# A change to a kernel

A Trainium2 kernel in raw Bass. Each change is traced through the code before it is run; then its result is given, and at the end why.

## The inputs

From the reference program:

~~~python
D_MODEL = 1024
BATCH = 1
SEQ = 128
DEPTH = 2
DEC_BATCH = 1
DEC_SEQ = 512
PAST_LEN = 128
GRID_W = 64
HEAD_DIM = 64
ROPE_BASE = 10000.0
Q_BLOCK = 128
NORM_EPS = 1e-6
NEG_INF = -1e30
DA_HEADS = 4
DA_QK = 32
DA_V = 2 * DA_QK
NA_HEADS = 4
NA_WIN_R = 8
NA_WIN_C = 16
NA_QCOLS = 16
NA_KCOLS = 2 * NA_WIN_C
SW_HEADS = 4
SW_KV_HEADS = 2
SW_WINDOW = 128
SW_BLOCK = SW_WINDOW
MLA_HEADS = 4
MLA_Q_RANK = 256
MLA_KV_RANK = 128
MLA_NOPE = 64
MLA_ROPE = 32
MLA_V = 64
N_BRANCH = 4
BRANCH_WIDTH = D_MODEL // 4
N_EXPERTS = 16
EC_CAPACITY = 2
D_EXPERT = 1024
IN_SIZES = (
    DA_HEADS * 2 * DA_QK, DA_HEADS * 2 * DA_QK, DA_HEADS * DA_V,
    NA_HEADS * HEAD_DIM, NA_HEADS * HEAD_DIM, NA_HEADS * HEAD_DIM,
    SW_HEADS * HEAD_DIM, SW_KV_HEADS * HEAD_DIM, SW_KV_HEADS * HEAD_DIM,
    MLA_Q_RANK, MLA_KV_RANK, MLA_ROPE,
)
IN_DIM = sum(IN_SIZES)
kernel_name = "hybrid_diffusion_prefix_step"
~~~

The reference program's inputs, by name, type and shape:

~~~text
x_prompt: float32 [1, 128, 1024]
x_sample: float32 [1, 512, 1024]
cache_diff_k: float32 [1, 2, 128, 4, 64]
cache_diff_v: float32 [1, 2, 128, 4, 64]
cache_na_k: float32 [1, 2, 128, 4, 64]
cache_na_v: float32 [1, 2, 128, 4, 64]
cache_swa_k: float32 [1, 2, 128, 2, 64]
cache_swa_v: float32 [1, 2, 128, 2, 64]
cache_mla_ckv: float32 [1, 2, 128, 128]
cache_mla_kpe: float32 [1, 2, 128, 32]
c: float32 [1, 1024]
c_ctx: float32 [1024]
w_mod: float32 [2, 1024, 6144]
b_mod: float32 [2, 6144]
g_norm1: float32 [2, 1024]
g_norm2: float32 [2, 1024]
w_in: float32 [2, 1024, 2464]
da_lambda: float32 [2, 4, 32]
da_subln: float32 [2, 64]
na_rpb: float32 [2, 4, 15, 31]
sw_sink: float32 [2, 4]
mla_q_norm: float32 [2, 256]
mla_w_uq: float32 [2, 256, 384]
mla_kv_norm: float32 [2, 128]
mla_w_ukv: float32 [2, 128, 512]
w_gate: float32 [2, 1024, 4096]
w_branch: float32 [2, 4, 256, 1024]
w_out: float32 [2, 1024, 1024]
w_router: float32 [2, 1024, 16]
w_e_gate: float32 [2, 16, 1024, 1024]
w_e_up: float32 [2, 16, 1024, 1024]
w_e_down: float32 [2, 16, 1024, 1024]
g_final: float32 [1024]
~~~

## The kernel

This version passes the check below. Parts that the changes do not touch are left out, as marked.

~~~python
import math
from contextlib import ExitStack
import numpy as np
import concourse.bass as bass
from concourse import mybir
F32 = mybir.dt.float32
F32R = mybir.dt.float32r
U32 = mybir.dt.uint32
ALU = mybir.AluOpType
ACT = mybir.ActivationFunctionType
AX = mybir.AxisListType
D, L, P = 1024, 2, 128
NS, NP = 512, 128
T = (NS + NP) // P
TS = NS // P
KD = D // P
GRID_W, HEADS, HD, DQK = 64, 4, 64, 32
NOPE, ROPE_D = 64, 32
DM_ = NOPE + ROPE_D
QR, KVR = 256, 128
NE, DE, CAP_S, CAP_P = 16, 1024, 64, 16
CAP = CAP_S + CAP_P
EPS = 1e-6
IN_DIM = 2464
NEG = -1e30
LAM_INIT = [0.8 - 0.6 * math.exp(-0.3 * l) for l in range(L)]
NW = 512
KC = 2
NQ = KD // KC
RING = 8
HIGH = 4
# ... lines 32 to 47 stand in the diff
CH_GATE0 = 2 * NQ
LOOPED = NE // 2 - 1
CH_LAYER = CH_DENSE + NE * CH_EXP
N_CHUNKS = CH_MOD + L * CH_LAYER
W_IN = {"D": (2048, 416), "Aq": (0, 256), "Akv": (256, 512), "Bq": (768, 256), "Bkv": (1024, 512), "C": (1536, 512)}
GATES = [("D", 0), ("D", 1), ("A", 0), ("A", 1), ("B", 0), ("B", 1), ("C", 0), ("C", 1)]
BR_NO = {"A": 0, "B": 1, "C": 2, "D": 3}
STREAM = [("W", "D"), ("W", "Aq"), ("W", "Akv"), ("W", "Bq"), ("W", "Bkv"), ("G", 0), ("B", 0), ("G", 1), ("B", 1), ("W", "C"),
          ("G", 2), ("B", 2), ("G", 3), ("B", 3), ("G", 4), ("B", 4), ("G", 5), ("B", 5), ("G", 6), ("B", 6), ("G", 7), ("B", 7)]
CHUNKS_IN = {pc: 1 if pc[0] == "B" else NQ for pc in STREAM}
CHUNK0 = {pc: sum(CHUNKS_IN[x] for x in STREAM[:i]) for i, pc in enumerate(STREAM)}
CH_OUT = CH_DENSE - 2 * NQ
NEXT_W = W_IN["D"][1]
BLOCKS = [("D", 0), ("D", 1), ("D", 2), ("D", 3), ("A", 0), ("A", 1), ("B", 0), ("B", 1), ("C", 0), ("C", 1)]
def plan_units():
    units, passes = [], 0
    for bi, (br, b) in enumerate(BLOCKS):
        order = [(hh, m) for hh in range(1 if br == "D" else 2) for m in range(T)]
# ... lines 66 to 86 left out
UNITS, N_PASS = plan_units()
N_UNIT = len(UNITS)
UNIT_OF = {p: i for i, u in enumerate(UNITS) for p in u["passes"]}
FIRST_UNIT = {bi: min(i for i, u in enumerate(UNITS) if u["bi"] == bi) for bi in range(len(BLOCKS))}
# ... lines 91 to 113 left out
def segments(u):
# ... lines 115 to 118 left out
    for k0, n in runs:
        a, w = k0 * P, n * P
        while w:
            s = min(w, NW - col % NW)
# ... lines 123 to 127 left out
def plan_steps():
    at = [[[], [], []] for _ in range(N_UNIT + 2)]
    def spread(items, s0, s1):
        weight = [W_IN[pc[1]][1] if pc[0] == "W" else NW for _, pc, _, _ in items]
# ... lines 132 to 159 left out
def plan_uses():
    order = [x for name in ("D", "Aq", "Akv") for x in parts(("W", name))] + [("prep", 0, g) for g in range(4)]
    order += [x for step in AT for slot in step for x in slot] + TAIL
    use, freed, full, at, before, last, open_at = {}, {}, {}, {}, {}, [None, None], None
    n, turned = {"act": 0, "dve": 0, "full": 0}, {}
    for x in order:
# ... lines 166 to 171 left out
        if x[:3] not in use:
            r = use[x[:3]] = len(use)
            at[r] = 1 - at[r - 1] if open_at is None and r else (1 - open_at if r else 0)
            before[r], last[at[r]] = last[at[r]], r
# ... lines 176 to 207 left out
def width_of(g):
# ... lines 209 to 212 left out
                return W_IN[pc[1]][1]
    return NW
def plan_ring():
    slot, fills, free, hslot, hfree = [], [], [], [], []
    count, last, hlast = [0] * RING_E, [None] * RING_E, [None] * HIGH_E
    for g in range(N_CHUNKS):
        e = (g - CH_MOD) % CH_LAYER - CH_DENSE if g >= CH_MOD else -1
        a, h = (SLOT_E[e % RING_E], e % HIGH_E) if e >= 0 else (g % RING, g % HIGH)
        count[a] += 1
        slot.append(a)
        fills.append(count[a])
        free.append(None if last[a] is None else last[a] + 1)
        hslot.append(h)
        hfree.append(None if hlast[h] is None else hlast[h] + 1)
        last[a] = hlast[h] = g
    return slot, fills, free, hslot, hfree
SLOT, FILLS, SLOT_FREE, HSLOT, HIGH_FREE = plan_ring()
# ... lines 230 to 236 stand in the diff
            count[name] = count.get(name, 0) + 1
            slot.append(name)
            fills.append(count[name])
            free.append(None if name not in last else last[name] + 1)
            last[name] = len(slot) - 1
    return slot, fills, free, sorted(count)
LATER_SLOT, LATER_FILLS, LATER_FREE, LATER_NAMES = plan_later()
def hybrid_step(nc, x_prompt, x_sample, cache_diff_k, cache_diff_v, cache_na_k, cache_na_v, cache_swa_k,
                cache_swa_v, cache_mla_ckv, cache_mla_kpe, c, c_ctx, w_mod, b_mod, g_norm1, g_norm2, w_in,
                da_lambda, da_subln, na_rpb, sw_sink, mla_q_norm, mla_w_uq, mla_kv_norm, mla_w_ukv, w_gate,
                w_branch, w_out, w_router, w_e_gate, w_e_up, w_e_down, g_final,
                k_ident, k_rope, k_mask_na, k_mask_sw,
                y_prompt, y_sample, new_diff_k, new_diff_v, new_na_k, new_na_v, new_swa_k, new_swa_v,
                new_mla_ckv, new_mla_kpe):
    ctx = ExitStack()
    with ctx:
        def sb(name, shape, dt=F32):
# ... lines 254 to 259 left out
        rpb_dram = nc.dram_tensor("rpb_padded", (L, HEADS * 15, 127), F32, kind="Internal").ap()
# ... lines 261 to 263 left out
        sb("ring_mem", [P, RING * KC * NW])
        att_at = nc.sbuf_base
        att = sb("att", [P, 9952])
        ring = nc.alloc_sbuf_tensor_at("ring", [P, RING_E, KC, NW], F32, offset=(ring_at + 31) // 32 * 32)
        low = over("low", [P, RING_E, KC, NW], ring_at, 0)
        high_at = nc.sbuf_base
        sb("high_mem", [P, HIGH * KC * NW])
        high = over("high", [P, HIGH_E, KC, NW], high_at, 0)
        hT = [sb("hT_high", [P, KD, T * P], F32R), sb("hT_low", [P, KD, T * P], F32R)]
        U_at = nc.sbuf_base
        U = sb("U", [P, 7680])
        M = sb("M", [P, 5120])
# ... lines 276 to 281 left out
        xt1, xt2 = rows(att, 0, D), rows(U, 0, D)
# ... lines 283 to 293 left out
        qA, kvA, qB, kvB = rows(U, 0, 256), rows(U, 1280, 512), rows(U, 3840, 256), rows(U, 5120, 512)
        uC = rows(U, 1280, 512)
        ropeC_tmp = U[:, 0:384]
        gate1_b = U[:, 5120:7168].rearrange("p (g n) -> p g n", g=2)
        O_SRC = {"D": uD, "A": qA, "B": qB, "C": uC}
        w_uq = M[:, 0:768].rearrange("p (k n) -> p k n", k=2)
        w_ukv = M[:, 768:1280]
        kvn_b = M[:, 1280:1408]
        vmla = M[:, 1408:2944].rearrange("p (k n) -> p k n", k=6)
        ckvT = M[:, 2944:3712]
        cqT = M[:, 3712:4992].rearrange("p (k n) -> p k n", k=2)
        merged = rows(M, 0, D)
        gate2_b = M[:, 4096:5120]
        gfin_b = M[:, 0:1024]
# ... lines 308 to 312 left out
        gain_b, shift_b = [two(M, 1408), two(M, 0)], [two(oTr, 0), two(M, 2 * D)]
        wo_tmp = oTr[:, 2048:2560]
        ybuf = oTr[:, 0:2048].rearrange("p (b n) -> p b n", b=2)
        sig = rows(sigr, 0, NW)
# ... lines 317 to 322 left out
        xe = U[:, 0:2048].rearrange("p (b n) -> p b n", b=2)
        xeT = [over("xeT_high", [P, 2, KD, CAP], U_at, 2048), over("xeT_low", [P, 2, KD, CAP], U_at, 3328)]
        hid = U[:, 4608:5632]
        hidT = [over("hidT_high", [P, KD, CAP], U_at, 5632), over("hidT_low", [P, KD, CAP], U_at, 6272)]
        oA = sb("oA", [P, 2, P])
        sqs = sb("sqs", [P, QR])
        mask_sw = sb("mask_sw", [P, 2, P])
        mask_na = sb("mask_na", [P, GRID_W])
        rope = sb("rope", [P, TS, 192])
        ident = sb("ident", [P, P])
        qn_b = sb("qn_b", [P, QR])
        lam_b = sb("lam_b", [P, 128])
        sub_b = sb("sub_b", [P, HD])
        sink_b = sb("sink_b", [P, HEADS])
        rpad = sb("rpad", [HEADS * 15, 127])
        rraw = sb("rraw", [HEADS * 15, 31])
        cT = sb("cT", [P, 2, KD])
        csf = sb("csf", [P, KD, 2])
        csT = sb("csT", [P, KD, 4], F32R)
        modrow = U[0:5, 2048:4096].rearrange("p (b n) -> p b n", b=2)
        modsum = U[0:2, 4096:6144].rearrange("p (b n) -> p b n", b=2)
        g_row = U[0:2, 6144:7168]
# ... lines 345 to 353 stand in the diff
        s10, v10, r10 = st[:, 20:30], st[:, 30:40], st[:, 40:50]
        s20, v20, r20 = st[:, 50:70], st[:, 70:90], st[:, 90:110]
        mx, negm, sm = st[:, 110:118], st[:, 118:126], st[:, 126:134]
        rinv, cmap, es = st[:, 134:142], st[:, 142:146], st[:, 154:158]
        lam, neglam = st[:, 148:150], st[:, 150:151]
        lg = sb("lg", [P, T, NE])
        lgs = sb("lgs", [P, 2, T])
        gateT = sb("gateT", [CAP, NE])
        idxT = sb("idxT", [CAP, NE], U32)
        gate_c = sb("gate_c", [CAP, 2])
        idx_s = sb("idx_s", [CAP, 2, 2], U32)
        idx_g = sb("idx_g", [CAP, 2, 2], U32)
        ps = [ctx.enter_context(nc.psum_tensor(f"bank{i}", [P, 1024], F32)) for i in range(4)]
        def bank(i, a=0, b=NW):
            return ps[i // 2][:, NW * (i % 2) + a:NW * (i % 2) + b]
        const_in, table_in = sem("const_in"), sem("table_in")
        ring_full = [sem(f"ring_full{i}") for i in range(RING_E)]
# ... lines 371 to 375 left out
        mod_row, mod_sum = sem("mod_row"), sem("mod_sum")
        mod_out = [sem(f"mod_out{i}") for i in range(2)]
# ... lines 378 to 380 left out
        later_used, later_ev, later_out = sem("later_used"), sem("later_ev"), sem("later_out")
# ... lines 382 to 387 left out
        norm_tr, norm_high, norm_low = sem("norm_tr"), sem("norm_high"), sem("norm_low")
# ... lines 389 to 434 left out
        def later_bank(n, q):
            return bank(LATER_BANKS[n][q // 2], QW * (q % 2), QW * (q % 2 + 1))[32 * q:32 * q + 2, :]
# ... lines 437 to 444 left out
        def bank_use(r, a=0, b=NW):
# ... lines 446 to 470 left out
        def _(sp):
            sp.dma_start(ident[:, :], k_ident).then_inc(const_in, 16)
            with nc.allow_non_contiguous_dma("columns of small vectors"):
                sp.dma_start(cT[:, 0, :], c_ctx.rearrange("(k p) -> p k", p=P)).then_inc(const_in, 16)
                sp.dma_start(cT[:, 1, :], c[0].rearrange("(k p) -> p k", p=P)).then_inc(const_in, 16)
            def fill(g, src, width=NW):
                if SLOT_FREE[g] is not None:
                    sp.wait_ge(ring_used, SLOT_FREE[g])
                sp.dma_start(ring[:, SLOT[g], :, 0:width], src).then_inc(ring_full[SLOT[g]], 16)
            for g in range(CH_MOD):
                q, k = divmod(g, KD)
                l, s = FIRST[q]
# ... lines 483 to 486 left out
            def later_fill(c):
                n, k = divmod(c, KD)
                l, s = LATER[n]
                if k == 0:
                    r = b_at[n]
# ... lines 492 to 494 left out
                sp.dma_start(later_slot[LATER_SLOT[c]], w_mod[l, k * P:(k + 1) * P, s * D:(s + 1) * D]).then_inc(later_full[LATER_SLOT[c]], 16)
            for l in range(L):
                if l:
# ... lines 498 to 501 left out
                    for k in range(2):
                        later_fill(TURN_NO * KD + k)
                row = lambda a: a.rearrange("(a n) -> a n", a=1)
                def small_loads():
# ... lines 506 to 515 left out
                    for dst, src in small:
                        sp.dma_start(dst, src).then_inc(small_in, 16)
                    for dst, src in [
# ... lines 519 to 527 left out
                    ]:
                        sp.dma_start(dst, src).then_inc(small_in, 16)
# ... lines 530 to 532 left out
                def dense(w, n0, width=NW, chunks=NQ):
# ... lines 534 to 538 left out
                for kind, i in STREAM:
                    if kind == "W":
# ... lines 541 to 546 left out
                        if l and i == "D":
                            sp.wait_ge(ring_used, chunk_no(l, 0))
                            for k in range(2, KD):
                                later_fill(TURN_NO * KD + k)
                    elif kind == "G":
                        dense(w_gate[l], BR_NO[GATES[i][0]] * D + GATES[i][1] * NW)
                    else:
                        dense(w_branch[l, BR_NO[GATES[i][0]]], GATES[i][1] * NW, chunks=1)
                for j in range(2):
                    dense(w_out[l], j * NW)
                g0 = chunk_no(l, CH_DENSE)
                def matrix(w, n, g, i=None):
                    for k in range(KD):
                        src = w[l].rearrange("e (k p) n -> p e k n", p=P)[:, bass.ds(n, 1), k:k + 1, :]
# ... lines 561 to 566 left out
                        if i is None and SLOT[g + k] == 13:
                            sp.wait_ge(x_new, T * (l + 1))
                            sp.wait_ge(xn_ready, T * (2 * l + 2))
                            for j in range(4):
                                later_fill(GAP_FIRST[l] * KD + j)
# ... lines 572 to 574 left out
                        sp.dma_start(ring[:, SLOT[g + k], :, :].rearrange("p h n -> p (h n)"),
                                     src.rearrange("p e k n -> p (e k n)")).then_inc(ring_full[SLOT[g + k]], 16)
# ... lines 577 to 589 left out
                for j in range(4, GAP_PARTS[l][2]):
                    later_fill(GAP_FIRST[l] * KD + j)
# ... lines 592 to 594 left out
                last_two(LOOPED)
        @block.tensor
        def _(pe):
            mm, tr = nc.tensor.matmul, nc.tensor.transpose
            def split_done(g, i=None):
                pe.wait_ge(low_dve, g + 1 if i is None else i * (2 * CH_EXP) + (g + 1))
            def turn4(dst, src, done):
                for k in range(4):
                    ins = tr(dst(k), src(k), ident[:, :])
                ins.then_inc(done, 1)
            pe.wait_ge(const_in, 16 * N_CONST)
            pe.wait_ge(cs_ready, 4)
            pe.wait_ge(pair_ready, 2)
            def mod_rows(q):
                for k in range(KD):
                    g = KD * q + k
                    pe.wait_ge(low_dve, g + 1)
# ... lines 612 to 618 stand in the diff
                        if k == 0:
                            ins = mm(bank(b)[0:2, :], csT[:, k, 0:2], low[:, g % RING, h, :], start=False, stop=False, skip_group_check=True)
                    ins.then_inc(ring_used, 1)
            def mod_tail(q):
                pe.wait_ge(mod_row, q + 1)
                pe.wait_ge(bm_full[q % 2], 16 * (q // 2 + 1))
# ... lines 625 to 631 stand in the diff
                pe.wait_ge(xn_ready, t + 1)
                if m >= 2:
                    pe.wait_ge(norm_low, 2 * (t - 1))
                for half in range(2):
                    b = banks + 2 * (m % 2) + half
                    turn4(lambda k: bank(b, k * P, (k + 1) * P),
                          lambda k: xn[:, m % 2, (4 * half + k) * P:(4 * half + k + 1) * P], norm_tr)
            for q in range(N_FIRST):
                mod_rows(q)
                if q:
                    mod_tail(q - 1)
            norm_turn(0, 0, 0)
            mod_tail(N_FIRST - 1)
            pe.wait_ge(ones_set, 1)
            def later_bias(n):
                pe.wait_ge(later_b[n % 2], 16 * (n // 2 + 1))
                for q in range(4):
                    mm(later_bank(n, q), ones[b_at[n]:b_at[n] + 1, :], box[n][b_at[n]:b_at[n] + 1, q * QW:(q + 1) * QW],
                       start=True, stop=False)
            def later_chunks(l, a, b, n0):
                for j in range(a, b):
# ... lines 653 to 658 stand in the diff
                        ins = mm(later_bank(n, q), csf[:, k, :], later_slot[LATER_SLOT[c]][:, q * QW:(q + 1) * QW],
                                 start=False, stop=(k == KD - 1))
                    ins.then_inc(later_used, 1)
            for l in range(L):
                q1, q2 = 2 * l, 2 * l + 1
                if l:
                    later_bias(TURN_NO)
                    later_chunks(l, 0, KD, TURN_NO)
                    pe.wait_ge(y_ready, NE * l + 1)
                    pe.wait_ge(xe_ready, 2 * NE * l)
                def bank_free(r):
                    if BEFORE[r] is not None:
                        by, n = FREED[BEFORE[r]]
                        if by == "act":
                            pe.wait_ge(tile_act, N_USE["act"] * l + n)
                        else:
                            pe.wait_ge(tile_dve, N_USE["dve"] * l + n)
# ... lines 676 to 711 left out
                def qm(m):
# ... lines 713 to 715 left out
                    for k in range(2):
                        ins = mm(bank(4 + 2 * (m % 2), 0, HEADS * DM_), cqT[:, k, m * P:(m + 1) * P], w_uq[:, k, :], start=(k == 0), stop=(k == 1))
# ... lines 718 to 720 left out
                for m in range(T):
                    if l and m == 0:
                        pe.wait_ge(later_ev, TURN_NO + 1)
                    if m < T - 1:
                        norm_turn(q1, m + 1, 0)
                    if l == 0 and m == 0:
                        pe.wait_ge(sum_ready, N_FIRST)
# ... lines 728 to 740 left out
                for kb in range(6):
                    ins = mm(bank(kb // 2, 256 * (kb % 2), 256 * (kb % 2) + 256), ckvT[:, kb * P:(kb + 1) * P],
# ... lines 743 to 745 left out
                def prep(bi, g):
# ... lines 747 to 764 left out
                    elif br == "D":
                        a, e = (0, 512) if g == 2 else (512, 768)
                        ins = mm(bank_use(r, 0, e - a)[0:NOPE, :], w_ukv[:, 128 * b:128 * b + NOPE], ckvT[:, a:e], start=True, stop=True)
# ... lines 768 to 771 left out
                def scores(ui):
# ... lines 773 to 784 left out
                    for i, (col, a, w) in enumerate(runs):
                        for (r0, rn), p in maps:
                            ins = mm(ps[p % 2][:, col:col + w], qT[r0:r0 + rn, b, un["m"] * P:(un["m"] + 1) * P],
# ... lines 788 to 790 left out
                def turn(ui):
# ... lines 792 to 798 left out
                    for i in range(len(un["kb"])):
                        dst = bank(4, i * P, (i + 1) * P) if i < 4 else bank(6, 0, P)
                        ins = tr(dst, prob[:, un["passes"][0] % 4, i * P:(i + 1) * P], ident[:, :])
                    ins.then_inc(t_full, 1)
                def values(gi):
                    group = GROUPS[gi]
                    last, kbs = group[-1], UNITS[group[0]]["kb"]
                    pe.wait_ge(t_act, N_UNIT * l + last + 1)
                    pe.wait_ge(t_dve, TAIL_BEFORE[N_UNIT] * l + TAIL_BEFORE[last + 1])
                    if gi:
                        pe.wait_ge(o_ev, N_GROUP * l + gi)
                    for i, kb in enumerate(kbs):
                        for z, v in enumerate(group):
                            un, pT = UNITS[v], probT[:, P_SLOT[v], i * P:(i + 1) * P]
                            ins = mm(bank(6, P, 2 * P)[HD * z:HD * (z + 1), :], v_src(un, kb), pT, start=(i == 0), stop=(i == len(kbs) - 1))
# ... lines 814 to 899 left out
                part = GAP_PARTS[l]
                later_bias(GAP_FIRST[l])
# ... lines 902 to 905 left out
                later_chunks(l, part[0], part[1], GAP_FIRST[l])
# ... lines 907 to 916 left out
                later_chunks(l, part[1], part[2], GAP_FIRST[l])
# ... lines 918 to 968 left out
                pe.wait_ge(later_ev, GAP_FIRST[l] + GAP_PARTS[l][2] // KD)
# ... lines 970 to 974 left out
        def _(act):
            A = nc.scalar.activation
            called = [0]
            def split_high(g, i=None):
                if i is None:
                    act.wait_ge(ring_full[SLOT[g]], 16 * FILLS[g])
                    if HIGH_FREE[g] is not None:
                        act.wait_ge(ring_used, HIGH_FREE[g])
                else:
                    act.wait_ge(ring_full[SLOT[g]], i * (16 * LOOP_FILLS) + 16 * FILLS[g])
                    act.wait_ge(ring_used, i * (2 * CH_EXP) + HIGH_FREE[g])
                w = width_of(g)
                A(high[:, HSLOT[g], :, 0:w], ring[:, SLOT[g], :, 0:w], ACT.Copy).then_inc(high_done, 1)
            def high_part(dst, src, done):
                return A(dst, src.rearrange("p (k n) -> p k n", k=4), ACT.Copy).then_inc(done, 1)
            act.wait_ge(const_in, 16 * N_CONST)
            for g in range(2):
                A(csf[:, :, g], cT[:, g, :], ACT.Silu).then_inc(cs_ready, 1)
            act.wait_ge(cs_ready, 2)
            A(csT[:, :, 0:2], csf[:, :, :], ACT.Copy).then_inc(cs_ready, 1)
            def mod_evac(q):
                act.wait_ge(ring_used, KD * (q + 1))
# ... lines 997 to 1003 stand in the diff
                    act.wait_ge(table_called, called[0])
                called[0] += 1
                A(spare, eps, func).then_inc(table_called, 1)
            def rms(q, m):
                t = T * q + m
                if q % 2:
                    act.wait_ge(x_new, T * (q // 2) + m + 1)
                else:
                    act.wait_ge(x_in[m], 16 * (q + 1))
                if t:
                    act.wait_ge(sd_ready, t)
                A(sq, xt_of(q)[:, m, :], ACT.Square, accum_out=ss[:, m:m + 1]).then_inc(sq_done, 1)
                act.wait_ge(sq_done, t + 1)
                A(sd[:, m:m + 1], ss[:, m:m + 1], ACT.Sqrt, bias=eps, scale=1.0 / D).then_inc(sd_ready, 1)
            def norm_highs(q, m):
                t = T * q + m
                for half in range(2):
# ... lines 1021 to 1025 left out
            for q in range(N_FIRST - 1):
                for k in range(KD):
                    split_high(KD * q + k + HIGH)
                    if q == N_FIRST - 2 and k == 0:
                        call_table(ACT.Sqrt)
                    if q == N_FIRST - 2 and k in (1, 3):
# ... lines 1032 to 1035 left out
            mod_evac(N_FIRST - 1)
# ... lines 1037 to 1039 left out
            def later_out_rows(n):
                act.wait_ge(later_used, KD * (n + 1))
                if n:
                    act.wait_ge(later_out, 16 * n)
                for q in range(4):
                    ins = A(box[n][0:2, q * QW:(q + 1) * QW], later_bank(n, q), ACT.Copy)
                ins.then_inc(later_ev, 1)
            for l in range(L):
                q1, q2 = 2 * l, 2 * l + 1
                def tile_out(pc, m):
# ... lines 1050 to 1052 left out
                    if kind == "W":
# ... lines 1054 to 1056 left out
                        A({"D": uD, "Aq": qA, "Akv": kvA, "Bq": qB, "Bkv": kvB, "C": uC}[name][:, m, :], bank_use(r, 0, w),
                          ACT.Copy).then_inc(tile_act, 1)
# ... lines 1059 to 1075 left out
                def ct_out(m):
                    act.wait_ge(ct_tr, 6 * l + m + 1)
                    b = m % 4
                    at = (m + 1) * P if m < T else 0
                    if m < T:
                        A(cqT[:, :, m * P:(m + 1) * P], bank(b, 0, 2 * P).rearrange("p (k n) -> p k n", k=2), ACT.Copy)
                    A(ckvT[:, at:at + P], bank(b, 2 * P, 3 * P), ACT.Copy)
                    for z in range(2):
                        ins = A(kT[NOPE:DM_, z, at:at + P], bank(b, 3 * P, 4 * P)[NOPE:DM_, :], ACT.Copy)
                    ins.then_inc(ct_ev, 1)
                if l:
                    call_table(ACT.Sqrt)
                    rms(q1, 0)
                    later_out_rows(TURN_NO)
                for m in range(T):
                    if m + 1 < T and (l or m):
                        rms(q1, m + 1)
                    if l or m:
                        norm_highs(q1, m)
                    if l and m == 0:
# ... lines 1096 to 1102 stand in the diff
                for m in range(T):
                    dense_tile(("W", "Aq"), m)
                    if m == 1:
                        act.wait_ge(c_var, l + 1)
                        A(r10, v10, ACT.Sqrt).then_inc(c_sd, 1)
                for m in range(T):
                    ct_out(m)
                    if m == T - 1:
                        ct_out(T)
                    dense_tile(("W", "Akv"), m)
                for z in range(3):
                    act.wait_ge(vm_full, 3 * l + z + 1)
                    A(vmla[:, 2 * z:2 * z + 2, :], bank(z).rearrange("p (k n) -> p k n", k=2), ACT.Copy).then_inc(vm_ev, 1)
                act.wait_ge(lam_z, l + 1)
                A(lam, lam, ACT.Exp).then_inc(lam_e, 1)
                def prep_out(bi, g):
                    br, b = BLOCKS[bi]
# ... lines 1120 to 1123 left out
                    if g < 2:
                        rows_n = DM_ if br == "D" else P
                        ins = A(qT[0:rows_n, z, a:e], bank_use(r, 0, n)[0:rows_n, :], ACT.Copy)
                    elif br == "C":
                        A(kT[0:64, z, a:e], bank_use(r, 0, n)[64 * b:64 * b + 64, :], ACT.Copy)
                        ins = A(kT[64:128, z, a:e], bank_use(r, 0, n)[64 * b:64 * b + 64, :], ACT.Copy)
                    else:
                        rows_n = NOPE if br == "D" else P
                        ins = A(kT[0:rows_n, z, a:e], bank_use(r, 0, n)[0:rows_n, :], ACT.Copy)
                    ins.then_inc(tile_act, 1)
                def turn_o_high(br, i):
                    ms = OT_M[i]
                    dst = oT[0][:, :, ms[0] * P:(ms[-1] + 1) * P]
                    if br == "A":
                        r = USE["oT", br, i]
                        wait_full(act, l, r)
                        A(dst, bank_use(r, 0, 2 * len(ms) * P).rearrange("p (k n) -> p k n", k=2), ACT.Copy).then_inc(ot_high, 1)
# ... lines 1141 to 1147 left out
                    A(dst.rearrange("p k (m n) -> p k m n", n=P), o_turned(br, ms), ACT.Copy).then_inc(ot_high, 1)
# ... lines 1149 to 1179 left out
                for ui in range(N_UNIT + 2):
# ... lines 1181 to 1185 left out
                    if 1 <= ui <= N_UNIT:
# ... lines 1187 to 1191 left out
                        A(probT[:, P_SLOT[v], 0:w], bank(4, 0, w), ACT.Copy).then_inc(t_act, 1)
# ... lines 1193 to 1203 left out
                A(w_r2[0][:, :, :], w_r, ACT.Copy).then_inc(wr_high, 1)
                for c in range(CH_OUT, CH_OUT + NQ):
                    split_high(chunk_no(l, c) + HIGH)
                def logits_out(m):
                    act.wait_ge(lgT_full, T * l + m + 1)
                    A(affT[:, m * P:(m + 1) * P], bank(6 + m % 2, 0, P)[0:NE, :], ACT.Copy).then_inc(lgT_ev, 1)
# ... lines 1210 to 1237 left out
                def hid_high(dst, n_exp):
                    for half in range(2):
                        act.wait_ge(hid_tr, n_exp * 2 + (half + 1))
                        high_part(dst[:, 4 * half:4 * half + 4, :], bank(6 + half, 0, 4 * CAP), hidT_high)
# ... lines 1242 to 1255 left out
                    for j in range(10 * NQ):
                        g = g0 + CH_GATE0 + j
                        if j == 2:
                            rows_high(1, n_exp * 2 + 2)
                        if j == 4 * NQ:
                            for half in range(2):
                                silu(half, n_exp + 1, i * (2 * CH_EXP) + g)
                        if j == 3 * NQ + 1:
                            hid_high(hidT[0], n_exp)
                        if j == 7 * NQ + 2:
                            hid_high(xeT[0][:, 0], n_exp + 1)
                        if j < 8 * NQ:
                            split_high(g + HIGH_E, i)
                        elif l + 1 < L and j < 8 * NQ + HIGH:
                            split_high(chunk_no(l + 1, j - 8 * NQ))
                act.wait_ge(lg_full, l + 1)
                for j in range(HIGH, HIGH_E):
# ... lines 1273 to 1280 stand in the diff
                    silu(half, NE * l, g0 + CH_GATE0)
                with act.Fori(0, LOOPED) as i:
                    expert(0, i)
                    expert(1, i)
                last_two(LOOPED)
            call_table(ACT.Sqrt)
            for m in range(T):
                rms(2 * L, m)
        @block.vector
        def _(dve):
            V = nc.vector
            steps = [0]
            def then(ins):
                steps[0] += 1
                ins.then_inc(dve_step, 1)
                dve.wait_ge(dve_step, steps[0])
            def split_low(g):
# ... lines 1298 to 1301 left out
            def low_part(dst, src, top, done):
                V.tensor_tensor(dst, src.rearrange("p (k n) -> p k n", k=4), top.bitcast(F32), ALU.subtract).then_inc(done, 1)
# ... lines 1304 to 1313 left out
                cc = cos.rearrange("p (o n) -> p o n", o=1).broadcast_to([P, heads, 4 * q])
                then(V.tensor_tensor(flat, flat, cc, ALU.mult))
                return V.tensor_tensor(flat, flat, tmp.rearrange("p (h n) -> p h n", h=heads), ALU.add)
            then(V.memset(rpad[:, :], 0.0))
            dve.wait_ge(const_in, 16 * N_CONST)
            V.memset(eps, EPS).then_inc(eps_set, 1)
            V.memset(ones[:, :], 1.0).then_inc(ones_set, 1)
            dve.sem_inc(hid_ready, BUF)
            dve.sem_inc(y_ready, 1)
            V.tensor_tensor(pair_sum[:, :], ident[0:5, 0:2], ident[0:5, 2:4], ALU.add).then_inc(pair_ready, 1)
            dve.wait_ge(pair_ready, 1)
            V.tensor_scalar(pair_sum[:, :], pair_sum[:, :], ident[0:5, 4:5], None, ALU.add).then_inc(pair_ready, 1)
            dve.wait_ge(cs_ready, 3)
            V.tensor_tensor(csT[:, :, 2:4], csf[:, :, :], csT[:, :, 0:2].bitcast(F32), ALU.subtract).then_inc(cs_ready, 1)
            def mod_copy(q):
                dve.wait_ge(mod_sum, q + 1)
                if q >= 2:
                    dve.wait_ge(mod_out[q % 2], 16 * (q // 2))
# ... lines 1332 to 1338 stand in the diff
                        ins = V.tensor_copy(dst, src)
                ins.then_inc(sum_ready, 1)
            def stats(q, m, last=False):
                t = T * q + m
                xt = xt_of(q)
                dve.wait_ge(sd_ready, t + 1)
                then(V.reciprocal(rstd[:, m:m + 1], sd[:, m:m + 1]))
                if m >= 2 and not last:
                    dve.wait_ge(norm_tr, 2 * (t - 1))
                    if q % 2:
                        dve.wait_ge(xn_out[m % 2], xn_store(q // 2, m) - 16)
                if last:
                    V.scalar_tensor_tensor(out=xt[:, m, :], in0=xt[:, m, :], scalar=rstd[:, m:m + 1], in1=gfin_b,
                                           op0=ALU.mult, op1=ALU.mult).then_inc(xn_ready, 1)
                else:
                    g = 1 if m < TS else 0
                    if m in (0, TS):
                        dve.wait_ge(gain_in[1 - g], 32 * (q + 1))
# ... lines 1357 to 1367 left out
            for q in range(N_FIRST - 1):
# ... lines 1369 to 1372 left out
            for k in range(HIGH):
                split_low(CH_MOD - KD + HIGH + k)
                if k == 1:
                    mod_copy(N_FIRST - 3)
# ... lines 1377 to 1380 left out
            mod_copy(N_FIRST - 2)
            norm_lows(0, 0, 0)
            split_low(CH_MOD + 1)
            mod_copy(N_FIRST - 1)
            for g in range(CH_MOD + 2, CH_MOD + HIGH):
                split_low(g)
            for l in range(L):
# ... lines 1388 to 1426 left out
                for m in range(T):
# ... lines 1428 to 1430 left out
                    src = bank(4 + 2 * (m % 2), 0, HEADS * DM_)
                    dst = uD[:, m, 0:HEADS * DM_]
                    if m == T - 1:
                        V.tensor_copy(dst, src).then_inc(qm_ready, 1)
                        continue
                    then(V.tensor_copy(dst, src))
                    X = dst.rearrange("p (h n) -> p h n", h=HEADS)[:, :, NOPE:DM_].rearrange("p h (a j q) -> p h a j q", a=2, j=2)
# ... lines 1438 to 1486 left out
                def gate_mul(j, m):
# ... lines 1488 to 1490 left out
                    dst = merged[:, m, j % 2 * NW:(j % 2 + 1) * NW] if j < 2 else sig[:, m, :]
                    V.scalar_tensor_tensor(out=dst, in0=sig[:, m, :], scalar=1.0, in1=bank_use(r),
# ... lines 1493 to 1594 left out
                def residual(half, m, g):
                    cols = slice(half * NW, (half + 1) * NW)
# ... lines 1597 to 1634 left out
                for a, n, r0, rounds in ((0, NS, 0, CAP_S // 8), (NS, NP, CAP_S, CAP_P // 8)):
                    for r in range(rounds):
                        v8 = slice(r0 + 8 * r, r0 + 8 * r + 8)
                        src = affT[:, a:a + n]
                        then(V.max(top_v[:, v8], src))
                        then(V.max_index(top_i[:, v8], top_v[:, v8], src))
                        if r < rounds - 1:
                            then(V.match_replace(src, top_v[:, v8], src, -1.0))
# ... lines 1643 to 1657 left out
                def y_half(half, e, used, first=4):
                    dve.wait_ge(ring_used, used)
                    return V.scalar_tensor_tensor(out=ybuf[0:CAP, e, half * NW:(half + 1) * NW], in0=bank(first + half)[0:CAP, :],
                                                  scalar=gate_c[:, e:e + 1], in1=gate2_b[0:CAP, half * NW:(half + 1) * NW],
                                                  op0=ALU.mult, op1=ALU.mult)
                g0 = chunk_no(l, CH_DENSE)
                def hid_product(n_exp, used):
                    dve.wait_ge(ring_used, used)
                    for half in range(2):
                        dve.wait_ge(silu_ready, n_exp * 2 + (half + 1))
                        V.tensor_tensor(hid[0:CAP, half * NW:(half + 1) * NW], sil[0:CAP, half, :], bank(2 + half)[0:CAP, :], ALU.mult).then_inc(hid_ready, 1)
# ... lines 1669 to 1672 left out
                def hid_low(dst, top, n_exp):
                    for half in range(2):
                        ks = slice(4 * half, 4 * half + 4)
                        dve.wait_ge(hidT_high, n_exp * 2 + (half + 1))
                        low_part(dst[:, ks, :], bank(6 + half, 0, 4 * CAP), top[:, ks, :], hidT_low)
# ... lines 1678 to 1739 left out
            for m in range(T):
                dve.wait_ge(x_in[m], 16 * (2 * L + 1))
                stats(2 * L, m, last=True)
        @block.gpsimd
        def _(pool):
# ... lines 1745 to 1761 left out
            def bias_in(q):
                l, s = FIRST[q]
                if q >= 2:
                    pool.wait_ge(mod_sum, q - 1)
                pool.dma_start(modrow[4:5, q % 2, :], b_mod[l:l + 1, s * D:(s + 1) * D]).then_inc(bm_full[q % 2], 16)
            def gain_row_in(q):
                l, s = FIRST[q]
                pool.dma_start(g_row, (g_norm1, g_norm2)[s // 3][l:l + 1, :].broadcast_to([2, D])).then_inc(g_row_in, 16)
            def mod_store(q):
                l, s = FIRST[q]
                pool.wait_ge(sum_ready, q + 1)
                pool.dma_start(mod_dram[l][:, s * D:(s + 1) * D], modsum[:, q % 2, :]).then_inc(mod_out[q % 2], 16)
            def later_store(n):
                l, s = LATER[n]
                pool.wait_ge(later_ev, n + 1)
                pool.dma_start(mod_dram[l][:, s * D:(s + 1) * D], box[n][0:2, :]).then_inc(later_out, 16)
# ... lines 1778 to 1790 left out
            for l in range(L):
# ... lines 1792 to 1794 left out
                    pool.wait_ge(xe_tr, 2 * NE * l)
                for m in range(T):
                    pool.dma_start(xt1[:, m, :], tok_in(l, m)).then_inc(x_in[m], 16)
                    if l and m in (0, 3):
                        shift_row(q1, 1 if m == 0 else 0)
                if l:
                    later_store(TURN_NO)
                    pool.wait_ge(later_out, 16 * (TURN_NO + 1))
                if l == 0:
                    for q in range(N_FIRST):
                        if q + 1 < N_FIRST:
                            bias_in(q + 1)
                        mod_store(q)
                        if q in GAINS[:-1]:
                            gain_row_in(GAINS[GAINS.index(q) + 1])
                        if q == 2:
                            for b in range(2):
                                pool.wait_ge(mod_out[b], 16)
# ... lines 1813 to 1819 stand in the diff
                    return rope_tile(X, rope_at[:, t0:t0 + w], rope_at[:, t0 + w:t0 + 2 * w], tmp, heads, d4)
                def kv_store(br, pairs):
                    for dst, src in pairs:
                        pool.dma_start(dst, src).then_inc(kv_out[br], 16)
                def tile_done(pc, m):
                    pool.wait_ge(tile_act, N_USE["act"] * l + count_of("dense", pc, m))
                flat = lambda t: t[0, l].rearrange("t h n -> t (h n)")
                pool.wait_ge(cn_ready, T * (l + 1))
                pool.wait_ge(table_in, 48)
                kv_store("D", [(new_mla_ckv[0, l], uD[:, T - 1, 256:384]), (new_mla_kpe[0, l], uD[:, T - 1, 384:416])])
                for m in range(TS):
                    rope_at = rope[:, m, :]
                    tile_done(("W", "Akv"), m)
                    then(rope_rows(qA[:, m, :], 0, rtmp, 8, 8))
                    rope_rows(kvA[:, m, 0:256], 0, rtmp, 8, 8).then_inc(rope_a, 1)
                    pool.wait_ge(rope_a, TS * l + m + 1)
                tile_done(("W", "Akv"), T - 1)
                kv_store("A", [(flat(new_diff_k), kvA[:, T - 1, 0:256]), (flat(new_diff_v), kvA[:, T - 1, 256:512])])
# ... lines 1838 to 1841 left out
                def na_load(b, h):
                    for r in range(2):
                        off = ((l * HEADS + 2 * b + h) * 15 + 1 - r) * 127
                        src = bass.AP(rpb_dram.tensor, off, [[1, GRID_W], [127, 14], [1, GRID_W]])
                        pool.dma_start(na_tab[64 * r:64 * r + 64, h, :].rearrange("p (j n) -> p j n", n=GRID_W), src).then_inc(natab_in[h], 16)
# ... lines 1847 to 1852 left out
                def na_reload(h):
                    last = UNITS[FIRST_UNIT[BLOCKS.index(("B", 0))] + 2 * (TS - 1) + h]["passes"][-1]
                    pool.wait_ge(s_max, N_PASS * l + last + 1)
# ... lines 1856 to 1870 left out
                for j in range(2, N_GATE):
# ... lines 1872 to 1879 left out
                    for m in range(T):
# ... lines 1881 to 1883 left out
                        dst = merged[:, m, j % 2 * NW:(j % 2 + 1) * NW]
                        G.tensor_tensor(dst, dst, sig[:, m, :], ALU.add).then_inc(g_add, 1)
# ... lines 1886 to 1898 left out
                    pool.wait_ge(xn_out[b], xn_store(l, 4 - b))
                def gather(b, ready):
                    pool.wait_ge(idx_ready, ready)
                    pool.sem_inc(pool_held, 1)
                    pool.indirect_dma_start(out=xe[0:CAP, b, :], out_offset=None, in_=xn_dram,
                                            in_offset=bass.IndirectOffsetOnAxis(ap=idx_g[:, b, 0:1], axis=0)).then_inc(xe_in[b], 16)
                def expert(e, i, rows=True):
                    n_exp = i * 2 + (NE * l + e)
                    if rows:
                        gather(e, i * 2 + (NE * l + e + 3))
                    pool.wait_ge(y_ready, n_exp + 2)
                    pool.sem_inc(pool_held, 1)
                    pool.indirect_dma_start(out=x_dram, out_offset=bass.IndirectOffsetOnAxis(ap=idx_s[:, e, 0:1], axis=0),
                                            in_=ybuf[0:CAP, e, :], in_offset=None, compute_op=ALU.add).then_inc(y_out, 16)
                    pool.wait_ge(y_out, n_exp * 16 + 16)
                    pool.sem_inc(added, 1)
                if l == 0:
# ... lines 1916 to 1922 stand in the diff
                pool.dma_start(gate2_b[CAP_S:CAP, :], mod_dram[l, 0:1, 5 * D:6 * D].broadcast_to([CAP_P, D])).then_inc(gate2_in, 16)
                if l + 1 < L:
                    for g in (1, 0):
                        gain_row(2 * (l + 1), g)
                else:
                    pool.dma_start(gfin_b, g_final.rearrange("(a n) -> a n", a=1).broadcast_to([P, D])).then_inc(gfin_in, 16)
                with pool.Fori(0, LOOPED) as i:
                    expert(0, i)
                    expert(1, i)
                expert(0, LOOPED, rows=False)
                expert(1, LOOPED, rows=False)
            pool.wait_ge(y_out, 16 * NE * L)
            pool.wait_ge(xe_tr, 2 * NE * L)
            q = 2 * L
            for m in range(T):
                pool.dma_start(xt1[:, m, :], tok_in(L, m)).then_inc(x_in[m], 16)
            for m in range(T):
                pool.wait_ge(xn_ready, T * q + m + 1)
                dst = y_sample[0, m * P:(m + 1) * P, :] if m < TS else y_prompt[0]
                pool.dma_start(dst, xt1[:, m, :]).then_inc(y_done, 16)
# ... lines 1943 to 1985 left out
~~~

## The check

Each version is built for the chip and then run in the instruction-level simulator with its race detector on. The run must end, and the outputs must be finite and agree with the reference within bounds. A version can fail by a data race, a semaphore race, a deadlock, NaN or inf, wrong values, a read of memory that it has not written, or a refusal by the build. The simulator fills memory that was never written with NaN and refuses most reads of bytes that still belong to an earlier tile.

## Change 1, to the kernel above

~~~diff
--- before.py
+++ after.py
@@ -32,16 +32,16 @@
 RING_E = 16
 HIGH_E = 8
 SLOT_E = [8, 9, 10, 11, 12, 0, 1, 2, 3, 4, 5, 6, 7, 13, 14, 15]
-FIRST = [(0, 0), (0, 1), (0, 2), (0, 4), (0, 3), (1, 1), (0, 5), (1, 4)]
+FIRST = [(0, 0), (0, 1), (0, 2), (0, 4), (1, 1), (1, 4), (0, 3)]
 N_FIRST = len(FIRST)
 GAINS = [q for q, (_, s) in enumerate(FIRST) if s in (1, 4)]
 CH_MOD = KD * N_FIRST
-LATER = [(1, 0), (1, 3), (1, 2), (1, 5)]
+LATER = [(1, 0), (1, 3), (0, 5), (1, 2), (1, 5)]
 QW = 256
-LATER_BANKS = [(3, 5), (4, 2), (2, 3), (3, 5)]
-GAP_PARTS = {0: (0, 11, 16), 1: (0, 6, 8)}
-GAP_FIRST = {0: 0, 1: 3}
-TURN_NO = 2
+LATER_BANKS = [(3, 5), (4, 2), (3, 5), (2, 3), (3, 5)]
+GAP_PARTS = {0: (0, 11, 24), 1: (0, 6, 8)}
+GAP_FIRST = {0: 0, 1: 4}
+TURN_NO = 3
 N_GATE = 8
 CH_DENSE = 6 * NQ + (NQ + 1) * N_GATE + 2 * NQ
 CH_EXP = 6 * NQ
@@ -230,7 +230,7 @@
 LOOP_FILLS = 2 * CH_EXP // RING_E
 def plan_later():
     slot, fills, free, count = [], [], [], {}
-    for vectors, names in (((0, 1), ["U5", "U6", "M0", "M1"]), ((2,), [f"U{i}" for i in range(7)]), ((3,), ["U5", "U6", "M0", "M1"])):
+    for vectors, names in (((0, 1, 2), ["U5", "U6", "M0", "M1", "M2"]), ((3,), [f"U{i}" for i in range(7)]), ((4,), ["U5", "U6", "M0", "M1"])):
         last = {}
         for i in range(KD * len(vectors)):
             name = names[i % len(names)]
@@ -345,9 +345,9 @@
         pair_sum = sb("pair_sum", [5, 2])
         ones = sb("ones", [P, 2])
         later_slot = {f"U{i}": U[:, i * D:(i + 1) * D] for i in range(7)}
-        later_slot.update({"M0": M[:, 0:D], "M1": M[:, D:2 * D]})
+        later_slot.update({"M0": M[:, 0:D], "M1": M[:, D:2 * D], "M2": M[:, 2 * D:3 * D]})
         box = [sigr[:, 1024:2048] if n == TURN_NO else M[:, 3 * D:4 * D] for n in range(len(LATER))]
-        b_at = [96 if n == TURN_NO else 32 * (n % 2 + 1) for n in range(len(LATER))]
+        b_at = [32, 64, 96, 96, 32]
         st = sb("st", [P, 160])
         spare = st[:, 8:9]
         ss, eps, sd, rstd = st[:, 0:5], st[:, 5:6], st[:, 10:15], st[:, 15:20]
@@ -612,7 +612,7 @@
                     if k == 0 and q >= 2:
                         pe.wait_ge(mod_row, q - 1)
                     for h in range(2):
-                        b = 2 * (q % 2) + h
+                        b = 2 * ((q + N_FIRST) % 2) + h
                         if k:
                             mm(bank(b)[0:2, :], csT[:, k, 0:2], low[:, g % RING, h, :], start=False, stop=False, skip_group_check=True)
                         ins = mm(bank(b)[0:4, :], csT[:, k, :], high[:, g % HIGH, h, :], start=(k == 0), stop=(k == KD - 1))
@@ -625,7 +625,7 @@
                 if q >= 2:
                     pe.wait_ge(sum_ready, q - 1)
                 for h in range(2):
-                    ins = mm(bank(4 + 2 * (q % 2) + h)[0:2, :], pair_sum[:, :], modrow[:, q % 2, h * NW:(h + 1) * NW], start=True, stop=True)
+                    ins = mm(bank(4 + 2 * ((q + N_FIRST) % 2) + h)[0:2, :], pair_sum[:, :], modrow[:, q % 2, h * NW:(h + 1) * NW], start=True, stop=True)
                 ins.then_inc(mod_sum, 1)
             def norm_turn(q, m, banks):
                 t = T * q + m
@@ -653,6 +653,8 @@
                     n, k = n0 + j // KD, j % KD
                     c = n * KD + k
                     if k == 0 and j:
+                        if j >= 2 * KD:
+                            pe.wait_ge(later_ev, n - 1)
                         later_bias(n)
                     pe.wait_ge(later_full[LATER_SLOT[c]], 16 * LATER_FILLS[c])
                     for q in range(4):
@@ -997,7 +999,7 @@
                 if q >= 2:
                     act.wait_ge(mod_sum, q - 1)
                 for h in range(2):
-                    ins = A(modrow[0:4, q % 2, h * NW:(h + 1) * NW], bank(2 * (q % 2) + h)[0:4, :], ACT.Copy)
+                    ins = A(modrow[0:4, q % 2, h * NW:(h + 1) * NW], bank(2 * ((q + N_FIRST) % 2) + h)[0:4, :], ACT.Copy)
                 ins.then_inc(mod_row, 1)
             def call_table(func):
                 if called[0]:
@@ -1096,7 +1098,7 @@
                         act.wait_ge(later_out, 16 * (TURN_NO + 1))
                     if l == 0 and m == 1:
                         for b in range(2):
-                            act.wait_ge(mod_out[b], 16 * (N_FIRST // 2))
+                            act.wait_ge(mod_out[b], 16 * ((N_FIRST + 1 - b) // 2))
                     if m:
                         dense_tile(("W", "D"), m - 1)
                 dense_tile(("W", "D"), T - 1)
@@ -1273,8 +1275,9 @@
                     split_high(g0 + j)
                 if l == 0:
                     later_out_rows(0)
+                    later_out_rows(1)
                 rows_high(0, 2 * NE * l)
-                later_out_rows(1 if l == 0 else GAP_FIRST[l])
+                later_out_rows(2 if l == 0 else GAP_FIRST[l])
                 for j in range(CH_GATE0):
                     split_high(g0 + j + HIGH_E)
                 for half in range(2):
@@ -1332,7 +1335,7 @@
                 if q in GAINS:
                     dve.wait_ge(g_row_in, 16 * (GAINS.index(q) + 1))
                 for h in range(2):
-                    dst, src = modsum[:, q % 2, h * NW:(h + 1) * NW], bank(4 + 2 * (q % 2) + h)[0:2, :]
+                    dst, src = modsum[:, q % 2, h * NW:(h + 1) * NW], bank(4 + 2 * ((q + N_FIRST) % 2) + h)[0:2, :]
                     if q in GAINS:
                         ins = V.scalar_tensor_tensor(out=dst, in0=src, scalar=1.0, in1=g_row[:, h * NW:(h + 1) * NW], op0=ALU.add, op1=ALU.mult)
                     else:
@@ -1813,7 +1816,7 @@
                             for g in (1, 0):
                                 mod_in(q1, g)
                     for b in range(2):
-                        pool.wait_ge(mod_out[b], 16 * (N_FIRST // 2))
+                        pool.wait_ge(mod_out[b], 16 * ((N_FIRST + 1 - b) // 2))
                 def rope_rows(X, t0, tmp, heads, d4):
                     w = 4 * d4
                     X = X.rearrange("p (h a j q) -> p h a j q", h=heads, a=2, j=2)
@@ -1916,7 +1919,9 @@
                     later_store(0)
                 gather(0, NE * l + 1)
                 gather(1, NE * l + 2)
-                last = 1 if l == 0 else GAP_FIRST[l]
+                if l == 0:
+                    later_store(1)
+                last = 2 if l == 0 else GAP_FIRST[l]
                 later_store(last)
                 pool.wait_ge(later_out, 16 * (last + 1))
                 pool.dma_start(gate2_b[0:CAP_S, :], mod_dram[l, 1:2, 5 * D:6 * D].broadcast_to([CAP_S, D])).then_inc(gate2_in, 16)
~~~

### Trace

1. The diff, in order.
 - Constants: `FIRST` has 7 entries; (0,5) moves to `LATER` and (0,3) moves to the end. `LATER` has 5, with new banks, `GAP_PARTS[0]` = (0,11,24), `GAP_FIRST[1]` = 4, `TURN_NO` = 3.
 - `plan_later`: group (0,1,2) over five slots with the new `M2`; groups (3,) and (4,).
 - `later_slot["M2"]` = M[:,2048:3072]; `b_at` = [32,64,96,96,32].
 - `mod_rows`, `mod_tail`, `mod_evac`, `mod_copy`: bank parity becomes (q + N_FIRST) % 2.
 - `later_chunks`: a wait on `later_ev` for j >= 16.
 - ACT and Pool: final `mod_out` waits become (N_FIRST + 1 - b) // 2.
 - ACT: an added `later_out_rows(1)`, and last number 2. Pool: an added `later_store(1)`, and last = 2.

2. Coverage of the modulation vectors. `FIRST` holds (0,0) to (0,4), (1,1) and (1,4); `LATER` holds (1,0), (1,3), (0,5), (1,2) and (1,5). That is 12 vectors, each once. The moved (0,5) feeds `gate2_b` of layer 0. Pool stores n=2 with `later_store(last)`, then runs `pool.wait_ge(later_out, 16 * (last + 1))`, which is 48, and only then loads `gate2_b` from `mod_dram`. Its read follows the completed store.

3. Gains. s is 1 or 4 at q = 1, 3, 4, 5, so `GAINS` = [1,3,4,5] where it used to be spaced by two. Can `g_row` be overwritten early? After `mod_store(3)`, which waits `sum_ready` >= 4, `gain_row_in(4)` is issued. `mod_copy(4)` waits `g_row_in` >= 48. `gain_row_in(5)` follows `mod_store(4)` and its `sum_ready` >= 5; `mod_copy(5)` waits 64. Only one load is outstanding at a time, and Pool needs only the copy before it, so there is neither overwrite nor circular wait.

4. Modulation banks. q=0 now uses banks 2,3 (row products) and 6,7 (pair sums); q=1 uses 0,1 and 4,5; q=6 uses 2,3 and 6,7. All four sites carry the same expression. `mod_rows(2)` reuses 2,3 after `mod_row` >= 1; `mod_tail(2)` reuses 6,7 after `sum_ready` >= 1. `norm_turn(0, 0, 0)` writes banks 0,1 last used by q=5; `mod_tail(5)` has already waited `mod_row` >= 6. At l=0, m=0, `norm_turn(q1, 1, 0)` writes 2,3, after `mod_tail(6)` waited `mod_row` >= 7. Both are evacuated.

5. `mod_out` counts. Buffer 0 gets q = 0,2,4,6, giving 64; the wait is 16 * (8 // 2) = 64. Buffer 1 gets q = 1,3,5, giving 48; the wait is 16 * (7 // 2) = 48. `mod_copy(6)` waits `mod_out[0]` >= 48, three stores. The `modrow` and `modsum` indices stay q % 2, as do `bm_full` and `mod_out`, so the data buffers and their semaphores agree.

6. Ring. `CH_MOD` is 56, divisible by RING = 8 and HIGH = 4, so dense chunks start in slot 0 as they did at 64. `FILLS` and the free counts are recomputed by `plan_ring`.

7. Later slots, group one: c=0..4 take U5,U6,M0,M1,M2; c=5 takes U5, free at `later_used` >= 1; c=16 takes U6 after c=11, count 12; c=23 takes M1 after c=18, count 19. SP emits c=4..23 in one run, and PE uses them in order, so each needed free count comes from a chunk already filled. The remaining question is whether the 19 is reachable: chunk 18 needs only `later_bias(2)`, whose DMA is issued at c=16.

8. M2's first write. `shift_b[1]` starts at M column 2048, so M2 covers shift data. Before c=0 SP waits `xn_ready` >= T * (2 * l + 2) = 10, and c=4 comes later on SP. PE transposes `xn` on that count, so normalised rows are complete then. The layer-1 gains at M column 1408 come after `later_out` >= 48, hence `later_ev` >= 3 and all 24 chunks. Whether another name in the omitted views occupies M[2048:3072] cannot be decided here. M2's group is used only in layer 0.

9. Bias rows. n=0,1,2 put biases in box partitions 32, 64, 96; results go to partitions 0:2. `ones` has P partitions, so `ones[96:97]` exists, and it was already the base for the turn vector. `later_b[0]` serves n=0,2,4 with waits 16, 32, 48; `later_b[1]` serves n=1,3 with 16, 32. Could n=2's increment meet n=0's wait? Before it SP has passed c=15, which needed `later_used` >= 11, after PE finished the n=0 wait. It cannot.

10. Later banks. n=0 and n=2 both use (3,5). Before `later_bias(2)` at j=16, PE executes `pe.wait_ge(later_ev, n - 1)`, which is 1, so ACT has read n=0. n=1 sits in (4,2), hence ACT may read it beside n=2's products without sharing a bank. PE's final wait is 0 + 24 // 8 = 3, covering n=1 and n=2. The Trainium skill's PSUM page puts the cleared bits at bank × written quadrant; the four pieces start at 0,32,64,96, so one piece's start does not clear another's.

11. Box handoff and possible cycle. ACT `later_out_rows(1)` waits `later_used` >= 16 and `later_out` >= 16. Pool runs `later_store(0)` before `gather(0, ...)`, so 16 arrives without the gathers. PE reaches count 16 in its second part. PE's omitted lines between the parts would matter only if they waited for `rows_high(0)`, which now follows `later_out_rows(1)`; nothing printed shows such a wait. Pool then gathers both row sets, stores n=1, and `later_out` reaches 32, which lets `later_out_rows(2)` write the box. PE's wait at j=16 needs only `later_ev` 1, already produced before any n=1 work. No printed cycle exists.

12. Layer 1. The turn vector n=3 needs `later_used` 32, `later_out` 48, PE `later_ev` 4 and Pool `later_out` 64. The gap vector n=4 needs used 40, out 64, and PE wait 4 + 1 = 5. These match n+1 and 8(n+1). Its group uses seven U slots, and `range(2, KD)` completes the first two early fills. n=4 keeps U5,U6,M0,M1 and banks (3,5) as the old last vector did, with bias row 32 in the M box.

13. Weighing. No fault follows from the printed lines. The riskiest access is the third accumulation into banks 3 and 5, closed by `pe.wait_ge(later_ev, n - 1)`; next is M2, closed by SP's `xn_ready` wait and Pool's `later_out` wait of 48. Residual risk lies in the omitted PE lines between the parts and the omitted views. The forecast is a pass.

Verdict before the run: it passes the check (chance of passing: 82 in 100).

### Result

The version passed the check.

## Why change 1 passed

A near version failed with a data race:

~~~text
PsumBankConflict: PSUM bank conflict (core 0): Activation READ(bank0) and the earlier PE WRITE(bank0) both use PSUM bank 0, partitions 0-31, and nothing orders them: the earlier instruction is PE instruction #240 and engine Activation is only synchronized with PE instructions through #234.
Prior Instruction I-1700 :  PE Matmult out=[dt.float32@bank0_set+384:[[1024, 128], [1, 128]]] in=[dt.float32@ident_set:[[128, 128], [1, 128]], dt.float32@att_set+5504:[[9952, 128], [1, 128]]] start_tensor_calc=True stop_tensor_calc=True is_transpose=True tile_size=(128, 128) tile_position=(0, 0)  update:S[norm_tr]++1
[cut]
~~~

From that version to this one:

~~~diff
--- before.py
+++ after.py
@@ -613,5 +613,5 @@
                         pe.wait_ge(mod_row, q - 1)
                     for h in range(2):
-                        b = 2 * (q % 2) + h
+                        b = 2 * ((q + N_FIRST) % 2) + h
                         if k:
                             mm(bank(b)[0:2, :], csT[:, k, 0:2], low[:, g % RING, h, :], start=False, stop=False, skip_group_check=True)
@@ -626,5 +626,5 @@
                     pe.wait_ge(sum_ready, q - 1)
                 for h in range(2):
-                    ins = mm(bank(4 + 2 * (q % 2) + h)[0:2, :], pair_sum[:, :], modrow[:, q % 2, h * NW:(h + 1) * NW], start=True, stop=True)
+                    ins = mm(bank(4 + 2 * ((q + N_FIRST) % 2) + h)[0:2, :], pair_sum[:, :], modrow[:, q % 2, h * NW:(h + 1) * NW], start=True, stop=True)
                 ins.then_inc(mod_sum, 1)
             def norm_turn(q, m, banks):
@@ -1000,5 +1000,5 @@
                     act.wait_ge(mod_sum, q - 1)
                 for h in range(2):
-                    ins = A(modrow[0:4, q % 2, h * NW:(h + 1) * NW], bank(2 * (q % 2) + h)[0:4, :], ACT.Copy)
+                    ins = A(modrow[0:4, q % 2, h * NW:(h + 1) * NW], bank(2 * ((q + N_FIRST) % 2) + h)[0:4, :], ACT.Copy)
                 ins.then_inc(mod_row, 1)
             def call_table(func):
@@ -1336,5 +1336,5 @@
                     dve.wait_ge(g_row_in, 16 * (GAINS.index(q) + 1))
                 for h in range(2):
-                    dst, src = modsum[:, q % 2, h * NW:(h + 1) * NW], bank(4 + 2 * (q % 2) + h)[0:2, :]
+                    dst, src = modsum[:, q % 2, h * NW:(h + 1) * NW], bank(4 + 2 * ((q + N_FIRST) % 2) + h)[0:2, :]
                     if q in GAINS:
                         ins = V.scalar_tensor_tensor(out=dst, in0=src, scalar=1.0, in1=g_row[:, h * NW:(h + 1) * NW], op0=ALU.add, op1=ALU.mult)
~~~

The tight place is the hand-over of banks 0 and 1 from modulation rows to the first norm transposes. `norm_turn(0, 0, 0)` writes banks 0 and 1 between `mod_rows(6)` and `mod_tail(6)`. The last wait on `mod_row` before it is the one in `mod_tail(5)`, for 6, which covers ACT's reads only through q=5.

With `b = 2 * ((q + N_FIRST) % 2) + h` and `N_FIRST` = 7, q=5 sits in banks 0,1 and is evacuated. q=6 sits in 2,3, which `norm_turn(q1, 1, 0)` reuses only after `mod_tail(6)` waits for `mod_row` 7.

The near version kept `2 * (q % 2) + h`, so q=6 used banks 0,1. `mod_evac(6)` waits for `ring_used` 56 and `mod_sum` 5, both reached on PE before the transposes, and the transposes do not wait for it. The message names a transpose into bank 0 at offset 384 that updates `norm_tr`, the fourth of the first `turn4`. The part shown does not name the ACT instruction; that is likely the `mod_evac(6)` copy. The count fits: last row matmul 234, two matmuls of `mod_tail(5)`, four transposes, 240.

The deciding rule, that another engine's access to a PSUM bank and quadrant must be ordered, comes from the message and agrees with the Trainium skill's page on PSUM. With 8 vectors, the last one, q=7, had odd parity and banks 2,3, which protected the passing kernel.

On a chip. No chip run of this version is shown, and a pass in the simulator leaves that open.

The trace in hindsight. The forecast was right, and step 4 decided it: it placed q=5 in banks 0,1, found `mod_row` 6 waited for before `norm_turn(0, 0, 0)`, and placed q=6 in 2,3. Step 13 ranks other accesses as riskier.

Step 11 is false in "already produced before any n=1 work". `later_ev` 1 needs `later_used` 8, and PE starts n=1 at j=8 with no printed wait on `later_ev`; the added wait starts at j=16. The conclusion does not need that order. Step 7 is too narrow in "chunk 18 needs only `later_bias(2)`": PE must also pass the added wait for `later_ev` 1, which step 10 names. Step 13 miscounts in "the third accumulation into banks 3 and 5": n=2 is the third vector but, after n=0, the second in those banks.

Steps 8, 11 and 13 rested partly on omitted lines: the omitted views and PE's work between the two parts. The pass settles both doubts for the simulator.

To carry over. When a change makes the number of items alternating between two PSUM bank pairs odd, find which pair the last item lands in. Check that the next user of that pair waits for that item's evacuation and not only for the one before it.
